# A change to a kernel

A Trainium2 kernel in Tile. Each change is traced through the code before it is run; then its result is given, and at the end why.

## The inputs

From the reference program:

~~~python
D_MODEL = 2048
BATCH = 1
SEQ = 256
DEPTH = 1
RET_HEADS = 8
RET_QK_DIM = 128
RET_V_DIM = 256
RET_CHUNK = 128
RET_ROPE_BASE = 10000.0
SWA_Q_HEADS = 32
SWA_KV_HEADS = 8
SWA_HEAD_DIM = 64
SWA_WINDOW = 128
SWA_BLOCK = 128
D_FF = 5632
NORM_EPS = 1e-6
NEG_INF = -1e30
RET_QK_W = RET_HEADS * RET_QK_DIM
RET_V_W = RET_HEADS * RET_V_DIM
SWA_Q_W = SWA_Q_HEADS * SWA_HEAD_DIM
SWA_KV_W = SWA_KV_HEADS * SWA_HEAD_DIM
IN_SIZES = [RET_QK_W, RET_QK_W, RET_V_W, RET_V_W, SWA_Q_W, SWA_KV_W, SWA_KV_W, D_MODEL, D_MODEL]
IN_WIDTH = sum(IN_SIZES)
IN_SPLITS = [int(v) for v in np.cumsum(IN_SIZES)[:-1]]
N_MOD = 9
kernel_name = 'hybrid_retention_swa_macaron_adaln'
_drawn_inputs = setup_inputs
def setup_inputs(seed: int = 0) -> dict:
    key = jax.random.key(seed)
    ks = jax.random.split(key, 18)
    f32 = jnp.float32
    D = D_MODEL
    def nrm(k, shape, scale):
        return jax.random.normal(k, shape, f32) * scale
    return {
        'x': nrm(ks[0], (BATCH, SEQ, D), 1.0),
        'c': nrm(ks[1], (BATCH, D), 1.0),
        'w_ada': nrm(ks[2], (DEPTH, D, N_MOD * D), 0.5 * D ** -0.5),
        'b_ada': nrm(ks[3], (DEPTH, N_MOD * D), 0.01),
        'norm_ffn1': 1.0 + nrm(ks[4], (DEPTH, D), 0.02),
        'w_ffn1_gu': nrm(ks[5], (DEPTH, D, 2 * D_FF), D ** -0.5),
        'w_ffn1_down': nrm(ks[6], (DEPTH, D_FF, D), D_FF ** -0.5),
        'norm_mix': 1.0 + nrm(ks[7], (DEPTH, D), 0.02),
        'w_in': nrm(ks[8], (DEPTH, D, IN_WIDTH), D ** -0.5),
        'w_ret_branch': nrm(ks[9], (DEPTH, RET_V_W, D), RET_V_W ** -0.5),
        'w_swa_branch': nrm(ks[10], (DEPTH, SWA_Q_W, D), SWA_Q_W ** -0.5),
        'w_out': nrm(ks[11], (DEPTH, D, D), D ** -0.5),
        'sinks': nrm(ks[12], (DEPTH, SWA_Q_HEADS), 1.0),
        'norm_ffn2': 1.0 + nrm(ks[13], (DEPTH, D), 0.02),
        'w_ffn2_gu': nrm(ks[14], (DEPTH, D, 2 * D_FF), D ** -0.5),
        'w_ffn2_down': nrm(ks[15], (DEPTH, D_FF, D), D_FF ** -0.5),
        'norm_final': 1.0 + nrm(ks[16], (D,), 0.02),
    }
def setup_inputs(seed=0):
    import zlib
    import numpy as np
    out = dict(_drawn_inputs(seed))
    spreads = {}
    factors = {'b_ada': 6.85,
     'norm_ffn1': 8.0,
     'norm_mix': 8.0,
     'sinks': 64.0,
     'norm_ffn2': 21.86,
     'norm_final': 8.57}
    for name, (base, spread) in spreads.items():
        noise = np.random.default_rng([zlib.crc32(name.encode()), seed]).standard_normal(out[name].shape)
        drawn = base * np.exp(spread * noise) if base else spread * noise
        out[name] = __import__('jax').numpy.asarray(drawn.astype(out[name].dtype))
    for name, factor in factors.items():
        out[name] = (out[name] * factor).astype(out[name].dtype)
    return out
~~~

## The kernel

This version passes the check below. Parts that the changes do not touch are left out, as marked.

~~~python
from contextlib import ExitStack
import numpy as np
import concourse.bass as bass
import concourse.tile as tile
from concourse import mybir
from concourse._compat import with_exitstack
F32 = mybir.dt.float32
F32R = mybir.dt.float32r
U16 = mybir.dt.uint16
AF = mybir.ActivationFunctionType
ALU = mybir.AluOpType
AX = mybir.AxisListType
PSUM = bass.MemoryType.PSUM
P = 128
S = 256
D = 2048
DFF = 5632
NT = S // P
KD = D // P
KF = DFF // P
CH = 512
KB = 4
EPS = 1e-6
RAWS = 4
EARLY = 8
RH, RDK, RDV = 8, 128, 256
QH, KVH, HD = 32, 8, 64
O_RQ, O_RK, O_RV, O_RG = 0, 1024, 2048, 4096
O_SQ, O_SK, O_SV, O_GR, O_GS = 6144, 8192, 8704, 9216, 11264
C_ID = 0
C_COS = C_ID + P
C_SIN = C_COS + NT * 64
C_MASK = C_SIN + NT * 64
C_DEC = C_MASK + 3 * P
C_END = C_DEC + RH * 2 * P
def constants():
# ... lines 37 to 44 left out
    before = np.where(i[None, :] > i[:, None], 0.0, -1e30).astype(f)
# ... lines 46 to 52 left out
    return np.ascontiguousarray(
        np.concatenate(
# ... lines 55 to 62 left out
            ],
            axis=1,
        ).astype(f)
    )
@with_exitstack
def layer_kernel(
# ... lines 69 to 73 left out
    b_ada,
    norm_ffn1,
    w_ffn1_gu,
    w_ffn1_down,
    norm_mix,
    w_in,
    w_ret_branch,
    w_swa_branch,
    w_out,
    sinks,
    norm_ffn2,
    w_ffn2_gu,
    w_ffn2_down,
    norm_final,
    consts,
    out,
):
    nc = tc.nc
    ctx.enter_context(tc.manual_schedule(engines={mybir.EngineType.SP}))
    b_ada = b_ada[0]
    one = ctx.enter_context(tc.tile_pool(name="one", bufs=1))
    raws = ctx.enter_context(tc.tile_pool(name="raws", bufs=RAWS))
    wsp = ctx.enter_context(tc.tile_pool(name="wsp", bufs=3))
    asp = ctx.enter_context(tc.tile_pool(name="asp", bufs=2))
    slots = ctx.enter_context(tc.tile_pool(name="slots", bufs=4))
    tmp = ctx.enter_context(tc.tile_pool(name="tmp", bufs=5))
    flat = ctx.enter_context(tc.tile_pool(name="flat", bufs=3))
    back = ctx.enter_context(tc.tile_pool(name="back", bufs=4))
    two = ctx.enter_context(tc.tile_pool(name="two", bufs=2))
    psa = ctx.enter_context(tc.tile_pool(name="psa", bufs=4, space=PSUM))
    psm = ctx.enter_context(tc.tile_pool(name="psm", bufs=2, space=PSUM))
    psd = ctx.enter_context(tc.tile_pool(name="psd", bufs=2, space=PSUM))
    uid = [0]
    def nm(s):
        uid[0] += 1
        return f"{s}_{uid[0]}"
    def acc_bank():
        return psa.tile([P, CH], F32, tag="acc", name=nm("pa"))
    def bank():
        return psm.tile([P, CH], F32, tag="ps", name=nm("ps"))
    def side_bank():
        return psd.tile([P, CH], F32, tag="pd", name=nm("pd"))
    def t512():
        return tmp.tile([P, CH], F32, tag="t512", name=nm("t"))
    def a512():
        return t512()
    def slot():
        return slots.tile([P, KD * S], F32, tag="slot", name=nm("slot"))
    def small(n, tag):
        return two.tile([P, n], F32, tag=tag, name=nm(tag))
    small_c = one.tile([P, C_DEC], F32, tag="small_c", name="small_c")
    ident = small_c[:, C_ID : C_ID + P]
    c_row = one.tile([P, D], F32, tag="row", name="c_row")[0:1, :]
    nc.sync.dma_start(c_row, c)
    b_rows = b_ada.rearrange("(k p) -> k p", p=P)
    rows = t512()
    def small_loads():
        nc.sync.dma_start(ident, consts[:, C_ID : C_ID + P])
        for i, src in enumerate((norm_ffn1, norm_mix, norm_ffn2)):
            nc.sync.dma_start(
                rows[i * KD : (i + 1) * KD, :P], src[0].rearrange("(k p) -> k p", p=P)
            )
        nc.sync.dma_start(rows[:, P : 2 * P], b_rows[:P])
        nc.sync.dma_start(rows[: 9 * KD - P, 2 * P : 3 * P], b_rows[P:])
    x_sb = one.tile([P, NT, D], F32, tag="x", name="x_sb")
    eps = one.tile([P, 1], F32, tag="eps", name="eps")
    nc.vector.memset(eps, EPS)
    ones = t512()[0:1, :P]
    nc.vector.memset(ones, 1.0)
    sink_b = one.tile([P, QH], F32, tag="sink", name="sink_b")
    cact = one.tile([P, D], F32, tag="cact", name="cact")
    for j in range(D // CH):
        pt = acc_bank()
        nc.tensor.matmul(pt, ones, c_row[:, j * CH : (j + 1) * CH], start=True, stop=True)
        nc.scalar.activation(cact[:, j * CH : (j + 1) * CH], pt, AF.Silu)
    gains = one.tile([P, 3, KD], F32, tag="gains", name="gains")
    bcols = one.tile([P, 9, KD], F32, tag="bcols", name="bcols")
    def columns_in():
        pt = bank()
        nc.tensor.transpose(pt[:, : 3 * KD], rows[: 3 * KD, :P], ident[: 3 * KD, : 3 * KD])
        nc.tensor.transpose(pt[:, P : 2 * P], rows[:, P : 2 * P], ident)
        nc.tensor.transpose(
            pt[:, 2 * P : P + 9 * KD],
            rows[: 9 * KD - P, 2 * P : 3 * P],
            ident[: 9 * KD - P, : 9 * KD - P],
        )
        nc.vector.tensor_copy(gains.rearrange("p g k -> p (g k)"), pt[:, : 3 * KD])
        nc.vector.tensor_copy(bcols.rearrange("p m k -> p (m k)"), pt[:, P : P + 9 * KD])
        for m in (1, 4, 7):
            nc.vector.tensor_scalar_add(bcols[:, m, :], bcols[:, m, :], 1.0)
    modc = one.tile([P, 9, KD], F32, tag="modc", name="modc")
    AQ = 4
    def ada_load(m, k, w, loads=1):
        src = w_ada[(m * KD + k) * P : (m * KD + k + 1) * P, :]
        for i in range(loads):
            at = slice(i * D // loads, (i + 1) * D // loads)
            nc.sync.dma_start(w[:, at], src[:, at])
    def ada_pass(k, w, sums, q, passes=AQ):
        at = slice(q * D // passes, (q + 1) * D // passes)
        nc.vector.tensor_tensor_reduce(
            out=w[:, at],
            in0=w[:, at],
            in1=cact[:, at],
            scale=1.0,
            scalar=0.0,
            op0=ALU.mult,
            op1=ALU.add,
            accum_out=sums[:, k, q : q + 1],
        )
    def ada_sums():
        return two.tile([P, KD, AQ], F32, tag="sums", name=nm("sums"))
    def ada_end(m, ks, sums, i=None, passes=AQ):
        dest = modc[:, m, ks]
        nc.vector.tensor_reduce(out=dest, in_=sums[:, ks, :passes], axis=AX.X, op=ALU.add)
        nc.vector.tensor_add(dest, dest, bcols[:, m, ks])
        if i is not None:
            nc.vector.tensor_mul(dest, dest, gains[:, i, ks])
    def raw_row():
        raw = raws.tile([P, KB, CH], F32, tag="raw", name=nm("raw"))
        return raw.rearrange("p k n -> p (k n)")
    def two_rows(both=None):
        both = slot() if both is None else both
        turn = [both[:, :D], both[:, D:]]
        def place():
            turn.append(turn.pop(0))
            return turn[-1]
        return place
    def conditioning(outputs, place, behind):
        tiles = [(m, k) for m, _, _ in outputs for k in range(KD)]
        held = {}
        step = 0
        for m, gain, row in outputs:
            sums = ada_sums()
            for k in range(KD):
                for q in range(AQ):
                    for i in range(step // AQ, min((step + pace["ahead"]) // AQ + 1, len(tiles))):
                        if i not in held:
                            held[i] = place()
                            ada_load(*tiles[i], held[i])
                    if behind is not None and step < 2 * AQ:
                        with tc.issue_after(behind.ins):
                            ada_pass(k, held[step // AQ], sums, q)
                    else:
                        ada_pass(k, held[step // AQ], sums, q)
                    step += 1
                    if k == KD - 1 and q == AQ - 1:
                        ada_end(m, slice(0, KD), sums, gain)
                        if row is not None:
                            gate_out(m, row)
                    yield
    def gate_out(m, row):
        ps = bank()
        nc.tensor.transpose(ps[:KD, :P], modc[:, m, :], ident)
        flat = t512()[:KD, :P]
        nc.scalar.mul(flat, ps[:KD, :P], row)
        nc.gpsimd.dma_start(gate_d[m // 3].rearrange("(k p) -> k p", p=P), flat)
    def gate_row():
        return one.tile([P, D], F32, tag="row", name=nm("row"))
    gate_d = [tc.dram_tile([D], F32, name=f"gate_d{i}") for i in range(3)]
    def gate_load(row, m):
        return nc.gpsimd.dma_start(row, gate_d[m // 3][None, :].broadcast_to([P, D]))
    pace = {"steps": iter(()), "rate": 0.0, "due": 0.0, "behind": None}
    def set_pace(outputs, halves, place, ahead):
        assert next(pace["steps"], None) is None
        pace["steps"] = conditioning(outputs, place, pace["behind"])
        pace["rate"] = len(outputs) * KD * AQ / halves
        pace["due"] = 0.0
        pace["ahead"] = ahead
    def tick():
        pace["due"] += pace["rate"]
        while pace["due"] >= 1.0:
            pace["due"] -= 1.0
            next(pace["steps"], None)
    turns = []
    def turn_step():
        for one_turn in list(turns):
            if next(one_turn, turns) is turns:
                turns.remove(one_turn)
    def soon(one_turn):
        next(one_turn)
        turns.append(one_turn)
    side = []
    def step():
        while side:
            try:
                next(side[0])
                break
            except StopIteration:
                side.pop(0)
    def load(w, kb, c0):
        raw = raws.tile([P, KB, CH], F32, tag="raw", name=nm("raw"))
        nc.sync.dma_start(raw, w[c0 // CH, :, kb * KB : (kb + 1) * KB, :])
        return raw
    def products(banks, ah, al, wh, wl, starts, ends, halves=range(NT)):
        n = ah.shape[1]
        for j in range(n):
# ... lines 270 to 281 left out
    def split(pool, tag, src, n, hi_engine="act"):
        k = src.shape[1]
        hi = pool.tile([P, 2, n], F32R, tag=tag + "h", name=nm(tag + "h"))[:, :k, :]
        lo = pool.tile([P, 2, n], F32R, tag=tag + "l", name=nm(tag + "l"))[:, :k, :]
        cast.append(nc.scalar.copy(hi, src).ins)
        del cast[:-1]
        low.append(nc.vector.tensor_sub(lo, src, hi.bitcast(F32)).ins)
        del low[:-1]
        return hi, lo
    cast, low, newest = [], [], []
    def pair_tile():
        return asp.tile([P, 2, CH], F32, tag="a", name=nm("a"))
    class Held:
        def __init__(self):
            self.hi = one.tile([P, KD, S], F32R, tag="hh", name=nm("hh"))
            self.lo = one.tile([P, KD, S], F32R, tag="hl", name=nm("hl"))
        def pair(self, k2):
            return self.hi[:, 2 * k2 : 2 * k2 + 2, :], self.lo[:, 2 * k2 : 2 * k2 + 2, :]
    class Whole:
        def __init__(self, tiles):
            self.tiles = tiles
        def pair(self, k2, home=None):
            t = self.tiles[k2 * 2 // KD]
            j = (2 * k2) % KD
            v = t.rearrange("p (k s) -> p k s", s=S)[:, j : j + 2, :]
            if home is None:
                both = pair_tile()
                home = [both[:, i].bitcast(F32R) for i in range(2)]
            hi, lo = (one_half.rearrange("p (k s) -> p k s", k=2) for one_half in home)
            nc.scalar.copy(hi, v)
            nc.vector.tensor_sub(lo, v, hi.bitcast(F32))
            return hi, lo
    def gemm_part(act, w, col0s, banks, kb, KT, ahead=None):
        pairs = [act.pair(kb * 2 + h) for h in range(2)]
        for i, c0 in enumerate(col0s):
# ... lines 317 to 327 left out
            turn_step()
    def gemm(act, w, col0s, KT=KD, ahead=None):
        banks = [[acc_bank() for _ in range(NT)] for _ in col0s]
        for kb in range(KT // KB):
            gemm_part(act, w, col0s, banks, kb, KT, None if kb else ahead)
            step()
        return banks
    def home_tile():
        return slots.tile([P, 2, KD * P], F32R, tag="slot", name=nm("home"))
    def views_of(home):
        return [home[:, i].rearrange("p (k n) -> p k n", n=CH) for i in range(2)]
    def home_views():
        return views_of(home_tile())
    def at_first_use(make):
        made = []
        def get():
            if not made:
                made.append(make())
            return made[0]
        return get
    def weight(w, kb, c0, home=None):
        raw = load(w, kb, c0)
        def part(h):
            src = raw[:, 2 * h : 2 * h + 2, :]
            if home is None:
                return split(wsp, "w", src, CH)
            hi, lo = (home[i][:, 2 * h : 2 * h + 2, :] for i in range(2))
            nc.scalar.copy(hi, src)
            nc.vector.tensor_sub(lo, src, hi.bitcast(F32))
            return hi, lo
        return part
    def weight_by_parts(w, kb, c0, home=None):
        raw = load(w, kb, c0)
        made = {}
        def high(h):
            if home is None:
                made[h] = [
                    wsp.tile([P, 2, CH], F32R, tag=tag, name=nm(tag)) for tag in ("wh", "wl")
                ]
            else:
                views = home()
                made[h] = [view[:, 2 * h : 2 * h + 2, :] for view in views]
            nc.scalar.copy(made[h][0], raw[:, 2 * h : 2 * h + 2, :])
        def low(h):
            hi, lo = made[h]
            pace["behind"] = nc.vector.tensor_sub(
                lo, raw[:, 2 * h : 2 * h + 2, :], hi.bitcast(F32)
            )
        return high, low, made
    def transpose_to(dest, src_of, n, ps=None):
        ps = ps or bank()
        for j in range(n):
            nc.tensor.transpose(ps[:, j * P : (j + 1) * P], src_of(j), ident)
        nc.any.tensor_copy(dest, ps[:, : n * P])
    def words(t):
        return t.bitcast(U16).rearrange("p (n i) -> p n i", i=2)
    def turn_by_dma(dest, src, pool=flat, tag="flat"):
        held = {}
        def apart():
            planes = pool.tile([P, CH], F32, tag=tag, name=nm("flat"))
            planes = planes.bitcast(U16).rearrange("p (i n) -> p i n", i=2)
            with tc.issue_after(cast[-1]):
                for i in range(2):
                    nc.scalar.copy(planes[:, i, :], words(src)[:, :, i])
            held["planes"] = planes
        def turn():
            turned = back.tile([P, 2, KB, P], U16, tag="back", name=nm("back"))
            nc.sync.dma_start_transpose(
                turned.rearrange("p i k n -> p (i k) n"),
                held["planes"].rearrange("p i n -> p (i n)"),
            )
            held["turned"] = turned
        into = dest.bitcast(U16).rearrange("p k (s i) -> p k s i", i=2)
        def together():
            with tc.issue_after(cast[-1]):
                for i in range(2):
                    nc.scalar.copy(into[:, :, :, i], held["turned"][:, i])
        return apart, turn, together
    def rsqrt(v, n):
        r = small(n, f"rs{n}")
        q = small(n, f"rq{n}")
        nc.scalar.activation(r, v, AF.Sqrt)
        nc.vector.reciprocal(r, r)
        nc.vector.tensor_mul(q, r, r)
        nc.vector.tensor_mul(q, q, v)
        nc.vector.tensor_scalar(
            out=q, in0=q, scalar1=-0.5, scalar2=1.5, op0=ALU.mult, op1=ALU.add
        )
        nc.vector.tensor_mul(r, r, q)
        return r
    def flat_tile():
        return flat.tile([P, CH], F32, tag="flat", name=nm("flat"))
    def square_sum(dest, src, unread=side_bank):
        nc.scalar.activation(unread(), src, AF.Square, accum_out=dest)
    def root_table():
        nc.scalar.activation(small(1, "root"), eps, AF.Abs_reciprocal_sqrt)
    def mean_of_three(ssq, t):
        b = small(1, "base")
        nc.vector.tensor_reduce(
            out=b, in_=ssq[:, t * 4 : t * 4 + 3], axis=AX.X, op=ALU.add
        )
        nc.vector.tensor_scalar(
            out=b, in0=b, scalar1=1.0 / D, scalar2=EPS, op0=ALU.mult, op1=ALU.add
        )
        return b
    HALF = -0.5
    class Root:
        def __init__(self, ssq, t):
            self.base = mean_of_three(ssq, t)
            self.last = ssq[:, t * 4 + 3 : t * 4 + 4]
            self.r, self.v, self.q = (small(1, tag) for tag in ("rs1", "var", "rq1"))
        def root(self):
            nc.scalar.activation(
                self.r, self.last, AF.Abs_reciprocal_sqrt, bias=self.base, scale=1.0 / D
            )
        def mean(self):
            nc.vector.tensor_scalar(
                out=self.v, in0=self.last, scalar1=1.0 / D, scalar2=self.base,
                op0=ALU.mult, op1=ALU.add,
            )
        def near(self):
            nc.vector.scalar_tensor_tensor(
                out=self.q, in0=self.v, scalar=self.r, in1=self.r, op0=ALU.mult, op1=ALU.mult
            )
        def nearer(self):
            nc.vector.scalar_tensor_tensor(
                out=self.r, in0=self.q, scalar=-3.0, in1=self.r, op0=ALU.add, op1=ALU.mult
            )
        def all(self):
            for piece in (self.root, self.mean, self.near, self.nearer):
                piece()
            return self.r
    def modulated(held, k, src, m_shift, act=False):
        h = t512()[:, :S]
        scale = modc[:, m_shift + 1, k : k + 1]
        shift = modc[:, m_shift, k : k + 1]
        if act:
            nc.scalar.activation(h, src, AF.Identity, bias=shift, scale=scale)
        else:
            nc.vector.tensor_scalar(
                out=h, in0=src, scalar1=scale, scalar2=shift, op0=ALU.mult, op1=ALU.add
            )
        nc.scalar.copy(held.hi[:, k, :], h)
        nc.vector.tensor_sub(held.lo[:, k, :], h, held.hi[:, k, :].bitcast(F32))
    def add_gated(bank, t, c0, gate, ssq):
        y = t512()
        xs = x_sb[:, t, c0 : c0 + CH]
        nc.vector.tensor_mul(y, bank, gate[:, c0 : c0 + CH])
        nc.vector.tensor_add(xs, xs, y)
        ci = c0 // CH
        square_sum(ssq[:, t * 4 + ci : t * 4 + ci + 1], xs)
    def later(work, then=None, quick=False):
        (a0, t0, m0), (a1, t1, m1) = work
        order = [a0, a1, None, None, None, t0, t1, None, m0]
        for f in order[:7] + order[7 + quick :]:
            yield
            if f is not None:
                f()
        m1()
        if then is not None:
            then()
    def later_by_pairs(work):
        for apart, _, _ in work:
            apart()
        for _ in range(5):
            yield
        for a in range(0, len(work), 2):
            for which in (1, 2):
                yield
                for parts in work[a : a + 2]:
                    parts[which]()
    def later_by_three(work):
        (a0, t0, m0), (a1, t1, m1), (a2, t2, m2), (a3, t3, m3) = work
        yield
        for fs in (
            (a0,), (a1,), (a2,), (), (t0, t1), (t2,), (a3,), (m0,), (m1,), (m2,), (), (t3,),
            (), (m3,),
        ):
            for f in fs:
                f()
            yield
    def later_at_once(work):
        for which, steps in enumerate((4, 1, 0)):
            for parts in work:
                parts[which]()
            for _ in range(steps):
                yield
    def swiglu_up(banks_g, banks_u, tiles, ci, parts=None, by_dma=False):
        k0 = ci * KB
        dest = tiles[k0 // KD].rearrange("p (k s) -> p k s", s=S)
        kk = k0 % KD
        work = []
        for t in range(NT):
            s = t512()
            g, u = banks_g[t], banks_u[t]
            if parts is not None:
                nc.vector.tensor_add(s, g, parts[0][t])
                nc.vector.tensor_add(parts[1][t], u, parts[1][t])
# ... lines 526 to 536 left out
        if work:
            turns.append(later(work))
    def ffn_up(held, w, tiles, first, bg=None, turned=(), ahead=None):
        for ci in range(first, DFF // CH):
            bg = bg or gemm(held, w, [ci * CH])[0]
            bu = gemm(held, w, [DFF + ci * CH], ahead=ahead)[0]
            swiglu_up(bg, bu, tiles, ci, by_dma=ci in turned)
            bg = ahead = None
    ORDERED = {mybir.EngineType.PE, mybir.EngineType.DVE, mybir.EngineType.Activation}
    def spare_of(held):
        return [
            t[:, KD // 2 :, :].rearrange("p (k a) s -> p k (a s)", a=2)
            for t in (held.hi, held.lo)
        ]
    def down_product(act, w, gate, KT, spare, before, after):
        ssq = small(NT * 4, "ssq")
        banks = gemm(act, w, [0, CH], KT=KT)
# ... lines 554 to 557 left out
        banks = [[acc_bank() for _ in range(NT)] for _ in c0s]
# ... lines 559 to 561 left out
        with tc.manual_schedule(engines=ORDERED):
# ... lines 563 to 565 left out
            def place(kb, h):
                if kb >= a:
                    halves = home[:, (kb - a) * 2 + h].rearrange("p (i n) -> p i n", i=2)
                    return [halves[:, i] for i in range(2)]
                if kb == a - 1:
                    return None
                return [back.tile([P, CH], F32R, tag="back", name=nm("back")) for _ in range(2)]
# ... lines 573 to 585 left out
            steps = [step for kb in (a - 2, a, a - 1, b) for step in late[kb]]
            def last(t, which):
                for kb, h, (wh, wl) in which:
                    products(
                        banks[1], *pairs[kb][h], wh, wl, kb + h == 0, kb == b and h == 1, [t]
                    )
# ... lines 592 to 597 left out
            def gated(t):
                y[t] = t512()
                nc.vector.tensor_mul(y[t], banks[1][t], gate[:, c0 : c0 + CH])
            def added(t):
                xs = x_sb[:, t, c0 : c0 + CH]
                nc.vector.tensor_add(xs, xs, y[t])
            def squared(t):
                square_sum(
                    ssq[:, t * 4 + 3 : t * 4 + 4], x_sb[:, t, c0 : c0 + CH], flat_tile
                )
# ... lines 608 to 612 left out
    ORDER = """
# ... lines 614 to 621 left out
    ON_ACT = (2, 3, 3, 3, 2, 3, 3, 3)
    def into_norm(m_shift, w, c0, c1):
        held = Held()
        banks = []
        ahead = {}
        parts = {}
        def before():
            wt = weight(w, 0, c0, home_views())
            for h in range(2):
                parts[0, h] = wt(h)
        def after(roots, adding, tail):
# ... lines 633 to 638 left out
            def norm(t, kb):
                xn[t, kb] = flat_tile()
                xs = x_sb[:, t, kb * CH : (kb + 1) * CH]
                nc.vector.tensor_scalar(
                    out=xn[t, kb], in0=xs, scalar1=roots[t].r, scalar2=HALF,
                    op0=ALU.mult, op1=ALU.mult,
                )
            def turn(t, kb):
                ps[t, kb] = bank(), side_bank()
                for j in range(KB):
                    js = slice(j * P, (j + 1) * P)
                    to = ps[t, kb][j >= ON_ACT[t * 4 + kb]]
                    nc.tensor.transpose(to[:, js], xn[t, kb][:, js], ident)
            def mods(t, kb, on_act):
                if (t, kb) not in hs:
                    hs[t, kb] = t512()
# ... lines 655 to 671 left out
            def of_held(t, kb):
                ks, ts = slice(kb * KB, (kb + 1) * KB), slice(t * P, (t + 1) * P)
                h4 = hs[t, kb].rearrange("p (k s) -> p k s", s=P)
                return h4, held.hi[:, ks, ts], held.lo[:, ks, ts]
            def high(t, kb):
                h4, hi, _ = of_held(t, kb)
                nc.scalar.copy(hi, h4)
            def low(t, kb):
                h4, hi, lo = of_held(t, kb)
                nc.vector.tensor_sub(lo, h4, hi.bitcast(F32))
            def head(t, kb, h):
                if not banks:
                    banks.extend(acc_bank() for _ in range(NT))
                k2 = kb * 2 + h
                products(
                    banks, *held.pair(k2), *parts[kb, h], k2 == 0, 2 * k2 + 2 == KD, [t]
                )
            whole = {"mul": gated, "add": added, "sq": squared, "tail": lambda i: tail[i]()}
            whole.update({"rs": lambda t: roots[t].root(), "v": lambda t: roots[t].mean()})
            whole.update({"q": lambda t: roots[t].near(), "r": lambda t: roots[t].nearer()})
            block = {"n": norm, "t": turn, "h": high, "l": low, "p": head}
            block["ma"] = lambda t, kb: mods(t, kb, True)
            block["md"] = lambda t, kb: mods(t, kb, False)
            for word in ORDER:
                name = word.rstrip("0123456789")
                if word[0] in "wx":
                    of, h, low_part = word[:-2], int(word[-2]), word[-1] == "d"
                    wide[of][low_part](h)
                    if low_part and of != "x":
                        parts[int(of[1]), h] = wide[of][2][h]
                elif name in whole:
                    whole[name](int(word[len(name) :]))
                else:
                    block[name](*map(int, word[len(name) :]))
            ahead.update(wide["x"][2])
        return held, banks, ahead, before, after
    gu, dn = w_ffn1_gu[0], w_ffn1_down[0]
    held = Held()
    part = [slot() for _ in range(3)]
    tiles = [slot(), part[0]]
    ring = [tiles[0][:, :D], tiles[0][:, D:]]
    beside = [pair_tile() for _ in range(2)]
    behind = [[back.tile([P, CH], F32, tag="back", name=nm("back")) for _ in range(NT)] for _ in range(2)]
    def part_of(n):
        if n < 2:
            return behind[n]
        if n >= 14:
            return [beside[n - 14][:, t, :] for t in range(NT)]
        at = ((n - 2) % 4) * NT * CH
        return [part[(n - 2) // 4][:, at + t * CH : at + (t + 1) * CH] for t in range(NT)]
    early = [ada_sums() for _ in range(2)]
    passes = 2
    rows_of = {}
    def place(m, k):
        if k < 1:
            rows_of[m, k] = raw_row()
        else:
            ring.append(ring.pop(0))
            rows_of[m, k] = ring[-1]
        ada_load(m, k, rows_of[m, k], 2 if k < 2 else 1)
    place(1, 0)
    for t in range(NT):
        nc.sync.dma_start(x_sb[:, t, :], x[0, t * P : (t + 1) * P, :])
    small_loads()
    place(0, 0)
    place(1, 1)
    place(0, 1)
    columns_in()
    def group(ks):
        for k in ks:
            for m in (1, 0):
                if (m, k) not in rows_of:
                    place(m, k)
                for q in range(passes):
                    ada_pass(k, rows_of[m, k], early[m], q, passes)
                if ks[0] == 0:
                    ada_end(m, slice(k, k + 1), early[m], 0 if m else None, passes)
                yield
        if ks[0] > 0:
            for m in (1, 0):
                ada_end(m, slice(ks[0], ks[-1] + 1), early[m], 0 if m else None, passes)
        for k in ks:
            ps = bank()
            for t in range(NT):
                xn = t512()[:, :P]
                nc.scalar.mul(xn, x_sb[:, t, k * P : (k + 1) * P], r[t])
                nc.tensor.transpose(ps[:, t * P : (t + 1) * P], xn, ident)
            modulated(held, k, ps[:, :S], 0, act=True)
    ssq = small(NT * 4, "ssq")
    for t in range(NT):
        for ci in range(4):
            square_sum(
                ssq[:, t * 4 + ci : t * 4 + ci + 1], x_sb[:, t, ci * CH : (ci + 1) * CH]
            )
    r = [Root(ssq, t).all() for t in range(NT)]
    for t in range(NT):
        nc.vector.tensor_scalar(out=r[t], in0=r[t], scalar1=HALF, scalar2=None, op0=ALU.mult)
    bounds = (0, 2, 6, 12, 16)
    groups = [range(a, b) for a, b in zip(bounds, bounds[1:])]
    banks, moved = {}, set()
    chunks = list(range(2 * EARLY))
    def load_blocks(n, ks):
        raw = raws.tile([P, KB, CH], F32, tag="raw", name=nm("raw"))
        c0 = (n % 2) * DFF + (n // 2) * CH
        nc.sync.dma_start(raw[:, : len(ks), :], gu[c0 // CH, :, ks[0] : ks[-1] + 1, :])
        return raw
    def visit(n, ks, ends, ticks=False):
        starts = n not in banks
        if starts:
            banks[n] = [acc_bank() for _ in range(NT)]
        raw_of = [(load_blocks(n, part), part) for part in (ks[:KB], ks[KB:]) if part]
        pieces = [
            (raw[:, a : a + 2, :], part[a : a + 2])
            for raw, part in raw_of
            for a in range(0, len(part), 2)
        ]
        for raw, part in pieces:
            a, b = part[0] - ks[0], part[-1] + 1 - ks[0]
            hl = slice(part[0], part[-1] + 1)
            wh, wl = split(wsp, "w", raw[:, : len(part), :], CH)
            products(
                banks[n],
                held.hi[:, hl, :],
                held.lo[:, hl, :],
                wh,
                wl,
                starts and a == 0,
                b == len(ks) and ends,
            )
            if ticks:
                tick()
    def to_parts(n):
        for p, b in zip(part_of(n), banks.pop(n)):
            if n in moved:
                nc.vector.tensor_add(p, p, b)
            else:
                nc.scalar.copy(p, b)
        moved.add(n)
    ROWS_FFN1 = [(2, None, 0.5), (4, 1, None), (3, None, None)]
    row_ring = []
    def place_row():
        return row_ring[0]() if row_ring else raw_row()
    for _ in group(groups[0]):
        pass
    for g, ks in enumerate(groups):
        final = g == len(groups) - 1
        if final:
            set_pace(ROWS_FFN1, 32 * 192 // 32, place_row, 1)
        order = chunks if (len(groups) - g) % 2 else chunks[::-1]
        coming = iter(()) if final else group(groups[g + 1])
        due = 0 if final else 2 * len(groups[g + 1])
        stay = () if final else order[-2:]
        for i, n in enumerate(order):
            visit(n, ks, n not in stay, final)
            if final:
                turn_step()
            last = len(order) - 2
            for _ in range((i + 1) * due // last - i * due // last if i < last else i == last):
                next(coming, None)
            if n in stay:
                continue
            if not final:
                to_parts(n)
            elif n % 2:
                swiglu_up(
                    banks.pop(n - 1),
                    banks.pop(n),
                    tiles,
                    n // 2,
                    (part_of(n - 1), part_of(n)),
# ... lines 842 to 847 left out
    pace["ahead"] = AQ
    ffn_up(held, gu, tiles, EARLY, turned=range(EARLY, DFF // CH))
    gate_in = gate_load(gate, 2)
    wi = w_in[0]
# ... lines 852 to 854 left out
    for t in range(NT):
        nc.gpsimd.dma_start(x_d[t], x_sb[:, t, :])
    soft = one.tile([P, NT * D], F32, tag="x", name="soft")
    planes_of = one.tile([P, D], F32, tag="row", name="planes_of")
    RATE_SOFT, RATE_AFTER = 0.25, 0.95
    row_ring.clear()
    set_pace([(7, 2, None), (6, None, None), (5, None, 1.0)], 192 / 0.95, place_row, 2)
    def rows_beside():
        for _ in range(7):
            yield
        row_ring.append(two_rows(one.tile([P, 2 * D], F32, tag="x", name="rows_x")))
        pace["ahead"] = AQ
    def in_chunk(c0):
        return gemm(held, wi, [c0])[0]
    with tc.issue_after(gate_in.ins):
        nc.gpsimd.dma_start(small_c[:, C_COS:], consts[:, C_COS:C_DEC])
        nc.gpsimd.dma_start(sink_b, sinks.broadcast_to([P, QH]))
    kvs = slot()
    skt = kvs[:, : KVH * S].rearrange("p (h s) -> p h s", h=KVH)
# ... lines 874 to 876 left out
    for t in range(NT):
        for g in range(2):
            kd = t512()
            nc.vector.tensor_copy(
                kd.rearrange("p (h a d) -> p h a d", h=4, a=2),
# ... lines 882 to 894 left out
    QUADS, HQ = QH // 4, 4
# ... lines 896 to 916 left out
        for ps, ns in ((late, slice(P, W3)), (early_q, slice(0, P))):
# ... lines 918 to 954 left out
    def quad_apart():
        with tc.issue_after(cast[-1]):
            for a in range(2):
                src = logits[:, 2 * a : 2 * a + 2, :].rearrange("p h n -> p (h n)")
                for i in range(2):
                    nc.scalar.copy(planes[:, a, i, :], words(src)[:, :, i])
    def quad_turn():
        turned = [pair_tile() for _ in range(2)]
        turned = [
            t.rearrange("p i n -> p (i n)").bitcast(U16)[:, : 4 * W3] for t in turned
        ]
        for a in range(2):
            nc.sync.dma_start_transpose(
                turned[a].rearrange("p (k n) -> p k n", n=P),
                planes[:, a].rearrange("p i n -> p (i n)"),
            )
        return turned
    def quad_together(turned):
        for a in range(2):
            into = turned_p[:, 2 * a : 2 * a + 2].rearrange("p h b q -> p (h b q)")
            with tc.issue_after(low[-1]):
                for i in range(2):
                    nc.vector.tensor_copy(
                        words(into)[:, :, i], turned[a][:, i * 2 * W3 : (i + 1) * 2 * W3]
                    )
# ... lines 980 to 994 left out
    def softmax_heads():
        turned = {}
        for at in range(4 * (QUADS + 1) + 2):
# ... lines 998 to 1006 left out
            if part == 3 and g >= 1:
                quad_together(turned.pop(g - 1))
                if g == QUADS:
                    dec.append(one.tile([P, D], F32, tag="row", name="dec"))
# ... lines 1011 to 1014 left out
    for ci in range(4):
# ... lines 1016 to 1021 left out
        def asking(ci=ci):
            asked.add(ci)
            if ci == 0:
                pace["rate"] = RATE_SOFT
                side.append(softmax_heads())
# ... lines 1027 to 1030 left out
        for ci in range(2):
# ... lines 1032 to 1061 left out
        ps = side_bank()
# ... lines 1063 to 1102 left out
    for ci in range(4):
# ... lines 1104 to 1107 left out
    def gates(p):
        sg = slot().rearrange("p (g i t n) -> p g i t n", g=2, i=2, t=NT)
        for g, off in ((0, O_GR), (1, O_GS)):
            for i in range(2):
                b = in_chunk(off + (2 * p + i) * CH)
                for t in range(NT):
                    nc.scalar.activation(sg[:, g, i, t, :], b[t], AF.Sigmoid)
        return sg
# ... lines 1116 to 1119 left out
    for ci in range(4):
# ... lines 1121 to 1154 left out
    x_sb = one.tile([P, NT, D], F32, tag="x", name="x_sb")
# ... lines 1156 to 1165 left out
    gf = one.tile([P, KD * S], F32, tag="hh", name="gf")[:, :D]
    spare = one.tile([P, 2, KD * P], F32R, tag="hl", name="spare")
    nc.gpsimd.dma_start(gf, norm_final[None, :].broadcast_to([P, D]))
    gate_load(gate, 8)
    def final(roots, adding, tail):
        for t in range(NT):
            o = [t512() for _ in range(4)]
            def scaled(ci):
                cs = slice(ci * CH, (ci + 1) * CH)
                if ci != 1:
                    nc.vector.tensor_mul(o[ci], x_sb[:, t, cs], gf[:, cs])
                else:
                    nc.vector.scalar_tensor_tensor(
                        out=o[ci], in0=x_sb[:, t, cs], scalar=HALF, in1=gf[:, cs],
                        op0=ALU.mult, op1=ALU.mult,
                    )
# ... lines 1182 to 1203 left out
_INS = [
# ... lines 1205 to 1222 left out
_BY_CHUNK = [
# ... lines 1224 to 1232 left out
_OUTS = [((1, S, D), "float32")]
def kernel(**inputs):
# ... lines 1235 to 1249 left out
    for name, v in given.items():
        a = _np.ascontiguousarray(v)
        arrays[f"in_{name}_dram"] = a
        args.append(
            nc.dram_tensor(
# ... lines 1255 to 1257 left out
    for i, (shape, dtype) in enumerate(_OUTS):
        dt = _mybir.dt.from_np(_np.dtype(dtype))
        args.append(nc.dram_tensor(f"out_{i}_dram", shape, dt, kind="ExternalOutput").ap())
# ... lines 1261 to 1266 left out
~~~

## The check

Each version is built for the chip and then run in the instruction-level simulator with its race detector on. The run must end, and the outputs must be finite and agree with the reference within bounds. A version can fail by a data race, a semaphore race, a deadlock, NaN or inf, wrong values, a read of memory that it has not written, or a refusal by the build. The simulator fills memory that was never written with NaN and refuses most reads of bytes that still belong to an earlier tile. Tile gives a tile its slot at its first write; tiles of one tag take their slots in the order in which the code first writes them, while other ready work may be reordered; a deadlock over slots is found when the kernel is built. The race detector takes semaphore waits and drains, with what follows from them, as order. Queue order serves between TensorE's matmuls and transposes, except in the row-tile case below; on another engine it does not order a compute instruction's write after an earlier compute instruction's read, whatever the distance. It also counts as data races, when nothing orders them, two engines on one PSUM bank and 32-partition quadrant, reads included; two matmuls from different row tiles of one tiling mode into one bank and quadrant; and two Pool instructions in which different Q7 cores both read or both write the same 16 partitions, the cores being counted from each operand's start partition. A wait on an engine's compute instruction covers its earlier compute instructions. Most reads of SBUF or PSUM bytes last written under another tensor's name are refused, padding included.

## Change 1, to the kernel above

~~~diff
--- before.py
+++ after.py
@@ -103,6 +103,7 @@
     psa = ctx.enter_context(tc.tile_pool(name="psa", bufs=4, space=PSUM))
     psm = ctx.enter_context(tc.tile_pool(name="psm", bufs=2, space=PSUM))
     psd = ctx.enter_context(tc.tile_pool(name="psd", bufs=2, space=PSUM))
+    HALF = -0.5
     uid = [0]
     def nm(s):
         uid[0] += 1
@@ -128,13 +129,14 @@
     b_rows = b_ada.rearrange("(k p) -> k p", p=P)
     rows = t512()
     def small_loads():
-        nc.sync.dma_start(ident, consts[:, C_ID : C_ID + P])
-        for i, src in enumerate((norm_ffn1, norm_mix, norm_ffn2)):
-            nc.sync.dma_start(
-                rows[i * KD : (i + 1) * KD, :P], src[0].rearrange("(k p) -> k p", p=P)
-            )
-        nc.sync.dma_start(rows[:, P : 2 * P], b_rows[:P])
-        nc.sync.dma_start(rows[: 9 * KD - P, 2 * P : 3 * P], b_rows[P:])
+        nc.scalar.dma_start(ident, consts[:, C_ID : C_ID + P])
+        nc.scalar.dma_start(rows[:, P : 2 * P], b_rows[:P])
+        nc.scalar.dma_start(rows[:KD, :P], norm_ffn1[0].rearrange("(k p) -> k p", p=P))
+        for i, src in enumerate((norm_mix, norm_ffn2)):
+            nc.gpsimd.dma_start(
+                rows[i * KD : (i + 1) * KD, 3 * P :], src[0].rearrange("(k p) -> k p", p=P)
+            )
+        nc.gpsimd.dma_start(rows[: 9 * KD - P, 2 * P : 3 * P], b_rows[P:])
     x_sb = one.tile([P, NT, D], F32, tag="x", name="x_sb")
     eps = one.tile([P, 1], F32, tag="eps", name="eps")
     nc.vector.memset(eps, EPS)
@@ -142,24 +144,27 @@
     nc.vector.memset(ones, 1.0)
     sink_b = one.tile([P, QH], F32, tag="sink", name="sink_b")
     cact = one.tile([P, D], F32, tag="cact", name="cact")
-    for j in range(D // CH):
+    def spread(j):
         pt = acc_bank()
         nc.tensor.matmul(pt, ones, c_row[:, j * CH : (j + 1) * CH], start=True, stop=True)
         nc.scalar.activation(cact[:, j * CH : (j + 1) * CH], pt, AF.Silu)
     gains = one.tile([P, 3, KD], F32, tag="gains", name="gains")
     bcols = one.tile([P, 9, KD], F32, tag="bcols", name="bcols")
-    def columns_in():
+    all_b = bcols.rearrange("p m k -> p (m k)")
+    def columns_first():
         pt = bank()
-        nc.tensor.transpose(pt[:, : 3 * KD], rows[: 3 * KD, :P], ident[: 3 * KD, : 3 * KD])
+        nc.tensor.transpose(pt[:, :KD], rows[:KD, :P], ident[:KD, :KD])
         nc.tensor.transpose(pt[:, P : 2 * P], rows[:, P : 2 * P], ident)
-        nc.tensor.transpose(
-            pt[:, 2 * P : P + 9 * KD],
-            rows[: 9 * KD - P, 2 * P : 3 * P],
-            ident[: 9 * KD - P, : 9 * KD - P],
-        )
-        nc.vector.tensor_copy(gains.rearrange("p g k -> p (g k)"), pt[:, : 3 * KD])
-        nc.vector.tensor_copy(bcols.rearrange("p m k -> p (m k)"), pt[:, P : P + 9 * KD])
-        for m in (1, 4, 7):
+        nc.scalar.mul(gains[:, 0, :], pt[:, :KD], HALF)
+        nc.scalar.copy(all_b[:, :P], pt[:, P : 2 * P])
+    def columns_rest():
+        pt = bank()
+        n, at = 2 * KD, 9 * KD - P
+        nc.tensor.transpose(pt[:, :n], rows[:n, 3 * P :], ident[:n, :n])
+        nc.tensor.transpose(pt[:, P : P + at], rows[:at, 2 * P : 3 * P], ident[:at, :at])
+        nc.vector.tensor_copy(gains[:, 1:, :].rearrange("p g k -> p (g k)"), pt[:, :n])
+        nc.vector.tensor_copy(all_b[:, P:], pt[:, P : P + at])
+        for m in (4, 7):
             nc.vector.tensor_scalar_add(bcols[:, m, :], bcols[:, m, :], 1.0)
     modc = one.tile([P, 9, KD], F32, tag="modc", name="modc")
     AQ = 4
@@ -184,8 +189,13 @@
         return two.tile([P, KD, AQ], F32, tag="sums", name=nm("sums"))
     def ada_end(m, ks, sums, i=None, passes=AQ):
         dest = modc[:, m, ks]
-        nc.vector.tensor_reduce(out=dest, in_=sums[:, ks, :passes], axis=AX.X, op=ALU.add)
-        nc.vector.tensor_add(dest, dest, bcols[:, m, ks])
+        if passes > 1:
+            nc.vector.tensor_reduce(
+                out=dest, in_=sums[:, ks, :passes], axis=AX.X, op=ALU.add
+            )
+            nc.vector.tensor_add(dest, dest, bcols[:, m, ks])
+        else:
+            nc.vector.tensor_add(dest, sums[:, ks, 0], bcols[:, m, ks])
         if i is not None:
             nc.vector.tensor_mul(dest, dest, gains[:, i, ks])
     def raw_row():
@@ -430,7 +440,6 @@
             out=b, in0=b, scalar1=1.0 / D, scalar2=EPS, op0=ALU.mult, op1=ALU.add
         )
         return b
-    HALF = -0.5
     class Root:
         def __init__(self, ssq, t):
             self.base = mean_of_three(ssq, t)
@@ -457,18 +466,15 @@
             for piece in (self.root, self.mean, self.near, self.nearer):
                 piece()
             return self.r
-    def modulated(held, k, src, m_shift, act=False):
-        h = t512()[:, :S]
-        scale = modc[:, m_shift + 1, k : k + 1]
-        shift = modc[:, m_shift, k : k + 1]
-        if act:
-            nc.scalar.activation(h, src, AF.Identity, bias=shift, scale=scale)
-        else:
-            nc.vector.tensor_scalar(
-                out=h, in0=src, scalar1=scale, scalar2=shift, op0=ALU.mult, op1=ALU.add
-            )
-        nc.scalar.copy(held.hi[:, k, :], h)
-        nc.vector.tensor_sub(held.lo[:, k, :], h, held.hi[:, k, :].bitcast(F32))
+    def modulated(h, k, src, m_shift):
+        nc.scalar.activation(
+            h, src, AF.Identity,
+            bias=modc[:, m_shift, k : k + 1], scale=modc[:, m_shift + 1, k : k + 1],
+        )
+    def parts_of_h(held, k, h):
+        h = h.rearrange("p (k s) -> p k s", s=S)
+        nc.scalar.copy(held.hi[:, k : k + 2, :], h)
+        nc.vector.tensor_sub(held.lo[:, k : k + 2, :], h, held.hi[:, k : k + 2, :].bitcast(F32))
     def add_gated(bank, t, c0, gate, ssq):
         y = t512()
         xs = x_sb[:, t, c0 : c0 + CH]
@@ -720,7 +726,6 @@
         at = ((n - 2) % 4) * NT * CH
         return [part[(n - 2) // 4][:, at + t * CH : at + (t + 1) * CH] for t in range(NT)]
     early = [ada_sums() for _ in range(2)]
-    passes = 2
     rows_of = {}
     def place(m, k):
         if k < 1:
@@ -729,46 +734,124 @@
             ring.append(ring.pop(0))
             rows_of[m, k] = ring[-1]
         ada_load(m, k, rows_of[m, k], 2 if k < 2 else 1)
-    place(1, 0)
+    def first_tile(n, k):
+        c0 = (n % 2) * DFF + (n // 2) * CH
+        at = 2 * n + k
+        nc.sync.dma_start(first_raw[:, at, :], gu[c0 // CH, :, k, :])
     for t in range(NT):
         nc.sync.dma_start(x_sb[:, t, :], x[0, t * P : (t + 1) * P, :])
     small_loads()
+    place(1, 0)
     place(0, 0)
+    first_raw = raws.tile([P, KB, CH], F32, tag="raw", name=nm("raw"))
+    for n in range(2):
+        first_tile(n, 0)
     place(1, 1)
     place(0, 1)
-    columns_in()
-    def group(ks):
-        for k in ks:
+    for n in range(2):
+        first_tile(n, 1)
+    ssq = small(NT * 4, "ssq")
+    r = small(NT, "rs2")
+    def square(t, ci, on_act):
+        dest = ssq[:, t * 4 + ci : t * 4 + ci + 1]
+        xs = x_sb[:, t, ci * CH : (ci + 1) * CH]
+        if on_act:
+            square_sum(dest, xs)
+            return
+        nc.vector.tensor_tensor_reduce(
+            out=flat_tile(), in0=xs, in1=xs, scale=1.0, scalar=0.0,
+            op0=ALU.mult, op1=ALU.add, accum_out=dest,
+        )
+    def turned_x(k0):
+        xn = [t512()[:, : 2 * P] for _ in range(NT)]
+        for t in range(NT):
+            nc.scalar.mul(xn[t], x_sb[:, t, k0 * P : (k0 + 2) * P], r[:, t : t + 1])
+        turned = [bank()[:, :S] for _ in range(2)]
+        for i in range(2):
+            for t in range(NT):
+                nc.tensor.transpose(
+                    turned[i][:, t * P : (t + 1) * P], xn[t][:, i * P : (i + 1) * P], ident
+                )
+        return turned
+    def group(ks, passes=2):
+        for k0 in ks[::2]:
+            for k in (k0, k0 + 1):
+                for m in (1, 0):
+                    if (m, k) not in rows_of:
+                        place(m, k)
+                    for q in range(passes):
+                        ada_pass(k, rows_of[m, k], early[m], q, passes)
+                    yield
             for m in (1, 0):
-                if (m, k) not in rows_of:
-                    place(m, k)
-                for q in range(passes):
-                    ada_pass(k, rows_of[m, k], early[m], q, passes)
-                if ks[0] == 0:
-                    ada_end(m, slice(k, k + 1), early[m], 0 if m else None, passes)
-                yield
-        if ks[0] > 0:
-            for m in (1, 0):
-                ada_end(m, slice(ks[0], ks[-1] + 1), early[m], 0 if m else None, passes)
-        for k in ks:
-            ps = bank()
+                ada_end(m, slice(k0, k0 + 2), early[m], 0 if m else None, passes)
+            h = t512()
+            for i, src in enumerate(turned_x(k0)):
+                modulated(h[:, i * S : (i + 1) * S], k0 + i, src, 0)
+            parts_of_h(held, k0, h)
+    banks, moved = {n: [acc_bank() for _ in range(NT)] for n in range(2)}, set()
+    def end_of(m, k):
+        dest = modc[:, m, k : k + 1]
+        nc.vector.scalar_tensor_tensor(
+            out=dest, in0=early[m][:, k, 0:1], scalar=early[m][:, k, 1:2],
+            in1=bcols[:, m, k : k + 1], op0=ALU.add, op1=ALU.add,
+        )
+        if m:
+            nc.vector.tensor_mul(dest, dest, gains[:, 0, k : k + 1])
+    def whole_products(k, h):
+        for n in range(2):
             for t in range(NT):
-                xn = t512()[:, :P]
-                nc.scalar.mul(xn, x_sb[:, t, k * P : (k + 1) * P], r[t])
-                nc.tensor.transpose(ps[:, t * P : (t + 1) * P], xn, ident)
-            modulated(held, k, ps[:, :S], 0, act=True)
-    ssq = small(NT * 4, "ssq")
-    for t in range(NT):
-        for ci in range(4):
-            square_sum(
-                ssq[:, t * 4 + ci : t * 4 + ci + 1], x_sb[:, t, ci * CH : (ci + 1) * CH]
-            )
-    r = [Root(ssq, t).all() for t in range(NT)]
-    for t in range(NT):
-        nc.vector.tensor_scalar(out=r[t], in0=r[t], scalar1=HALF, scalar2=None, op0=ALU.mult)
+                nc.tensor.matmul(
+                    banks[n][t], h[:, k * S + t * P : k * S + (t + 1) * P],
+                    first_raw[:, 2 * n + k, :], start=k == 0, stop=k == 1,
+                )
+    with tc.manual_schedule(engines=ORDERED):
+        spread(0)
+        spread(1)
+        square(0, 0, True)
+        spread(2)
+        for ci in (1, 2, 3):
+            square(0, ci, False)
+        square(1, 0, True)
+        spread(3)
+        square(1, 1, True)
+        columns_first()
+        for ci in (2, 3):
+            square(1, ci, False)
+        root_table()
+        ada_pass(0, rows_of[1, 0], early[1], 0, 2)
+        v, q = small(NT, "rvar"), small(NT, "rq2")
+        nc.vector.tensor_reduce(
+            out=v, in_=ssq.rearrange("p (t c) -> p t c", t=NT), axis=AX.X, op=ALU.add
+        )
+        nc.vector.tensor_scalar(
+            out=v, in0=v, scalar1=1.0 / D, scalar2=EPS, op0=ALU.mult, op1=ALU.add
+        )
+        nc.scalar.activation(r, v, AF.Abs_reciprocal_sqrt)
+        ada_pass(0, rows_of[1, 0], early[1], 1, 2)
+        nc.vector.tensor_mul(q, r, r)
+        nc.vector.tensor_mul(q, q, v)
+        nc.vector.scalar_tensor_tensor(
+            out=r, in0=q, scalar=-3.0, in1=r, op0=ALU.add, op1=ALU.mult
+        )
+        nc.vector.tensor_scalar_add(bcols[:, 1, :], bcols[:, 1, :], 1.0)
+        first_x = turned_x(0)
+        ada_pass(0, rows_of[0, 0], early[0], 0, 2)
+        end_of(1, 0)
+        ada_pass(0, rows_of[0, 0], early[0], 1, 2)
+        end_of(0, 0)
+        h = t512()
+        modulated(h[:, :S], 0, first_x[0], 0)
+        whole_products(0, h)
+        for m in (1, 0):
+            for i in range(2):
+                ada_pass(1, rows_of[m, 1], early[m], i, 2)
+            end_of(m, 1)
+        modulated(h[:, S:], 1, first_x[1], 0)
+        parts_of_h(held, 0, h)
+        whole_products(1, h)
+    columns_rest()
     bounds = (0, 2, 6, 12, 16)
     groups = [range(a, b) for a, b in zip(bounds, bounds[1:])]
-    banks, moved = {}, set()
     chunks = list(range(2 * EARLY))
     def load_blocks(n, ks):
         raw = raws.tile([P, KB, CH], F32, tag="raw", name=nm("raw"))
@@ -811,22 +894,28 @@
     row_ring = []
     def place_row():
         return row_ring[0]() if row_ring else raw_row()
-    for _ in group(groups[0]):
-        pass
     for g, ks in enumerate(groups):
         final = g == len(groups) - 1
         if final:
             set_pace(ROWS_FFN1, 32 * 192 // 32, place_row, 1)
         order = chunks if (len(groups) - g) % 2 else chunks[::-1]
-        coming = iter(()) if final else group(groups[g + 1])
+        coming = iter(()) if final else group(groups[g + 1], 1 if g == 0 else 2)
         due = 0 if final else 2 * len(groups[g + 1])
         stay = () if final else order[-2:]
         for i, n in enumerate(order):
+            if g == 0 and n < 2:
+                to_parts(n)
+                continue
             visit(n, ks, n not in stay, final)
             if final:
                 turn_step()
             last = len(order) - 2
-            for _ in range((i + 1) * due // last - i * due // last if i < last else i == last):
+            if g == 0:
+                by = [min(due, -(-(j - 1) * due // 12)) for j in (i, i + 1)]
+                by = by[1] - by[0]
+            else:
+                by = (i + 1) * due // last - i * due // last if i < last else i == last
+            for _ in range(by + (g == 0 and i == last)):
                 next(coming, None)
             if n in stay:
                 continue
~~~

### Trace

1. The diff in order:
 - `HALF` moves up, value unchanged.
 - `small_loads` goes to the ACT and Pool queues. The norm_mix and norm_ffn2 rows go to `rows[.., 3 * P :]`.
 - The Silu loop becomes `spread(j)` (PSUM tag acc).
 - `columns_in` splits into `columns_first` and `columns_rest` (tag ps, `gains`, `bcols`).
 - `ada_end` gains a one-pass branch.
 - `modulated` writes a given h, and `parts_of_h` splits two k blocks into `held`.
 - `first_raw` (tag raw), `square`, `turned_x`, a new `group`, preallocated `banks` for n = 0 and 1, `end_of`, `whole_products` and an ORDERED prologue appear.
 - The chunk loop skips `visit` for g = 0, n < 2, and counts `next(coming)` by a new formula.

2. Does every transposed row get written? KD = 16. `rows[:KD, :P]` holds norm_ffn1. The other two norms land on partitions 0..15 and 16..31 of columns 384..511. `rows[:, P : 2 * P]` holds 128 bias rows, and `rows[: 9 * KD - P, 2 * P : 3 * P]` holds 16. `columns_first` reads [:16] and 128 partitions; `columns_rest` reads n = 32 and at = 16. All are written under `rows`.

3. Sign and +1. `r` ends as (q - 3)·r, which is -2 times the root. The removed multiply of r by HALF is replaced by `nc.scalar.mul(gains[:, 0, :], pt[:, :KD], HALF)`, and only `gains[:, 0]` enters m = 1. Since h is (x·r)·scale + shift, the factor -2·-0.5 = 1 survives. The +1 for m = 1 is the separate add on `bcols[:, 1, :]` before `end_of(1, 0)`; m = 4 and 7 follow in `columns_rest`.

4. Prologue statistics. t = 0 squares ci 0 on ACT and 1, 2, 3 on DVE; t = 1 squares 0, 1 on ACT and 2, 3 on DVE. All eight `ssq` columns are written before `tensor_reduce` over "p (t c)". The scalar in `end_of` is `[P, 1]` fp32, as is in0. The pointer scalar and tensor inputs start at partition 0, so the quadrant hazard the Trainium skill describes for two SBUF inputs does not arise.

5. PSUM and slots in the prologue. Four spreads first-write the four acc slots. `banks[0]` and `banks[1]` are created earlier but first-written by `whole_products`, so they come after the spreads' slots are released by the Silu reads. Tag ps: `columns_first` takes one, `turned_x(0)` two; the third waits for the ACT reads of the first, which precede it. t512: rows, ones, two xn, and h make five of five. All close without a cycle.

6. `first_raw` at 2n + k: n = 0 gives c0 = 0, n = 1 gives c0 = 5632, block 11. `whole_products(k)` reads index 2n + k, and k = 0, 1 are start and stop. The raw slots are two rows, `first_raw` and one free, out of four. This part is sound.

7. Can the loop hang because n = 0 and 1 hold all four acc banks? groups has 4 entries, so at g = 0 `(4 - 0) % 2` is 0 and `order = chunks[::-1]`: 15, 14, ..., 1, 0. `visit(15)` needs two acc slots, while `to_parts(1)` and `to_parts(0)` come last in the code. Those copies need only `whole_products` and the four free "back" slots, and ACT is no longer ordered here, so they are ready work that may run first. Nothing printed makes them depend on visit 15, so no cycle follows.

8. How often is `coming` advanced at g = 0? groups[1] is range(2, 6) and due = 8. The new `group` yields after each (k, m): four yields per pair, eight in all. After the fourth yield of a pair it runs `ada_end`, `turned_x`, `modulated` and `parts_of_h`. For the last pair, k0 = 4, that tail needs a ninth `next`.

9. The counts, with f(j) = min(8, ceil((j - 1)·8/12)): f(0) = 0, f(1) = 0, f(2) = 1, f(3) = 2, f(8) = 5, f(13) = 8, f(14) = min(8, 9) = 8. For i = 0 the trip gives 0; i = 1 gives 1; i = 7 gives f(8) - f(7) = 5 - 4 = 1; i = 13 gives 0. The sum over i = 0..13 is f(14) - f(0) = 8. These are n = 15 down to 2.

10. The ninth should come from `by + (g == 0 and i == last)` with `last = len(order) - 2` = 14. At i = 14, n is 1, and `if g == 0 and n < 2: to_parts(n); continue` leaves before that line. At i = 15, n = 0 does the same. Is there another place that drains the generator? At g = 1 `coming` is rebound to `group(groups[2], 2)`; dropping a suspended generator does not execute its tail. The old loop reached i == last because it visited n = 1, so the ninth `next` was lost with the skip.

11. Consequence. The first pair, k0 = 2, finishes at the fifth `next`, so `held.hi[:, 2:4]` and `held.lo[:, 2:4]` are written. For k0 = 4 the sums exist, but `ada_end` and `parts_of_h(held, 4, h)` never run. No other printed line writes `held.hi[:, 4:6, :]` or its lo half in this phase: the prologue writes 0:2, later groups write 6 onward. At g = 1, `visit(0, range(2, 6))` forms pieces (2, 3) and (4, 5), and the second calls `products` with `held.hi[:, 4:6, :]`. `held` is the first tile of tags "hh" and "hl", so these bytes were never written and hold the NaN fill.

12. Remaining places. Groups 2 and 3 keep the old formula: due = 12 and i == 14 reaches the extra `next`, so their tails run. The body of `products` is partly left out, but it takes these slices as matmul operands.

13. Weighing: the lost ninth `next` is certain on every schedule, since it is fixed while the program is traced. No earlier build refusal or cycle was found. The forecast is a read of never-written `held` columns 4 and 5 in the second group's first visit; the same bytes would otherwise show as NaN.

Verdict before the run: it reads memory that it has not written, or goes out of bounds (chance of passing: 4 in 100).

### Result

The version read memory that it had not written, or went out of bounds.

~~~text
RuntimeError: Attempt to read data for sbuf tensor hh_3_112 (id: 17) accessed memory that's uninitialized
~~~

## Trying a fix

Steps 10 and 11 found it. `hh_3_112` is `held.hi`: `rows` and `ones` take names 1 and 2, `Held()` takes 3. A repair must supply the ninth `next` before group 1; `last - 1` (i = 13) is the last turn that reaches it.

~~~diff
--- before.py
+++ after.py
@@ -916,5 +916,5 @@
             else:
                 by = (i + 1) * due // last - i * due // last if i < last else i == last
-            for _ in range(by + (g == 0 and i == last)):
+            for _ in range(by + (g == 0 and i == last - 1)):
                 next(coming, None)
             if n in stay:
~~~

At i = 13 the eight yields are spent, so the extra `next` runs the tail for k0 = 4 and writes columns 4 and 5 of both halves before group 1 reads them. The tail takes two ps banks and three t512 tiles, as the k0 = 2 tail does, and adds no load. The risk is a second fault later in the run, which the early stop would have hidden; the printed lines show none. Chance of passing: 85 in 100.

The patched version passed the check.

The pass confirms the cure: the ninth `next` now falls at i = 13, after `visit(2)`, and group 1 read only written columns of `held`. It gives up no part of the change. It does not confirm anything on a chip, where the patched version was not run. The count still rests on two skipped turns at the end of `order`; skipping more than two there would need `last - 1` mended again, while skipping fewer would still reach i = 13.

## Why change 1 failed

The rule is that bytes must be written before they are read; it comes from the check and its message. Code after a generator's last `yield` runs only on one more `next`. Before the change, the i = 14 turn was visited and gave that extra `next` in every group but the final one, so each tail ran. A chip would meet the fault too (not run): by the code, blocks 4 and 5 are never computed, so it would multiply leftover bytes.

The trace in hindsight. Step 10 decided it; steps 8, 9 and 11 recount correctly.

One false step, without effect: step 12, "Groups 2 and 3 keep the old formula: due = 12". For groups[2] = range(6, 12) it is 12, but for groups[3] = range(12, 16) it is 2·4 = 8; i == 14 still gives the extra `next` in both.

The first result settles step 7's doubt: the build finished and the simulator reached a read, so no slot deadlock was found at build. The patched version passed too, so its earlier tail closed no cycle.

To carry over. When a change makes a loop skip some trips, and that loop advances a generator with code after its last yield, count the `next` calls that remain, the one past the last yield included, on the trips actually reached in the actual order.
